# A change to a kernel

A Trainium2 kernel in raw Bass. Each change is traced through the code before it is run; then its result is given, and at the end why.

## The inputs

From the reference program:

~~~python
D_MODEL = 1024
BATCH = 1
SEQ = 4096
DEPTH = 1
N_MEM = 256
D_MIX = D_MODEL
D_GLA = D_MIX // 2
GLA_HEADS = 4
GLA_DK = (D_GLA // 2) // GLA_HEADS
GLA_DV = D_GLA // GLA_HEADS
GLA_RANK = 16
GLA_NORMALIZER = 16.0
CHUNK = 64
D_POOL = D_MIX // 4
POOL_WINDOWS = (2, 4, 8, 16)
POOL_GROUP = D_POOL // len(POOL_WINDOWS)
D_MEM = D_MIX - D_GLA - D_POOL
MEM_HEADS = 4
MEM_DH = D_MEM // MEM_HEADS
EPS = 1e-6
SPLIT_SIZES = (
    GLA_HEADS * GLA_DK,
    GLA_HEADS * GLA_DK,
    D_GLA,
    GLA_RANK,
    D_GLA,
    D_POOL,
    D_POOL,
    D_MEM,
    D_MEM,
)
D_IN = int(sum(SPLIT_SIZES))
SPLIT_IDX = [int(i) for i in np.cumsum(SPLIT_SIZES)[:-1]]
kernel_name = "hybrid_gla_pool_memxattn_block"
_drawn_inputs = setup_inputs
def setup_inputs(seed: int = 0) -> dict:
    key = jax.random.key(seed)
    ks = jax.random.split(key, 14)
    f = jnp.float32
    return {
        "x": jax.random.normal(ks[0], (BATCH, SEQ, D_MODEL), f),
        "mem": jax.random.normal(ks[1], (BATCH, N_MEM, D_MODEL), f),
        "norm_g": 1.0 + 0.02 * jax.random.normal(ks[2], (D_MODEL,), f),
        "w_in": jax.random.normal(ks[3], (D_MODEL, D_IN), f) * D_MODEL ** -0.5,
        "w_gk_up": jax.random.normal(ks[4], (GLA_RANK, GLA_HEADS * GLA_DK), f) * GLA_RANK ** -0.5,
        "b_gk": 0.01 * jax.random.normal(ks[5], (GLA_HEADS * GLA_DK,), f),
        "gla_norm_g": 1.0 + 0.02 * jax.random.normal(ks[6], (GLA_DV,), f),
        "pool_w": jax.random.normal(ks[7], (len(POOL_WINDOWS), POOL_GROUP, POOL_GROUP), f) * POOL_GROUP ** -0.5,
        "pool_scale": 1.0 + 0.02 * jax.random.normal(ks[8], (D_POOL,), f),
        "mem_norm_g": 1.0 + 0.02 * jax.random.normal(ks[9], (D_MODEL,), f),
        "w_mem_kv": jax.random.normal(ks[10], (D_MODEL, 2 * D_MEM), f) * D_MODEL ** -0.5,
        "w_out": jax.random.normal(ks[11], (D_MIX, D_MODEL), f) * D_MIX ** -0.5,
        "final_g": 1.0 + 0.02 * jax.random.normal(ks[12], (D_MODEL,), f),
    }
def setup_inputs(seed=0):
    import zlib
    import numpy as np
    out = dict(_drawn_inputs(seed))
    spreads = {}
    factors = {'norm_g': 3.26,
     'b_gk': 52.401,
     'gla_norm_g': 194.51,
     'pool_scale': 110.64,
     'mem_norm_g': 63.144,
     'final_g': 24.219}
    for name, (base, spread) in spreads.items():
        noise = np.random.default_rng([zlib.crc32(name.encode()), seed]).standard_normal(out[name].shape)
        drawn = base * np.exp(spread * noise) if base else spread * noise
        out[name] = __import__('jax').numpy.asarray(drawn.astype(out[name].dtype))
    for name, factor in factors.items():
        out[name] = (out[name] * factor).astype(out[name].dtype)
    return out
~~~

## The kernel

This version passes the check below. Parts that the changes do not touch are left out, as marked.

~~~python
from contextlib import ExitStack
import numpy as np
import concourse.bass as bass
from concourse import mybir
ALU = mybir.AluOpType
ACT = mybir.ActivationFunctionType
AX = mybir.AxisListType
F32 = mybir.dt.float32
F16 = mybir.dt.float16
I32 = mybir.dt.int32
BF16 = mybir.dt.bfloat16
RMAX = bass.bass_isa.ReduceOp.absmax
P = 128
D = 1024
KT = D // P
TB = 256
NT = TB // P
CHUNK = 64
NC = TB // CHUNK
HEADS = 4
DK = 64
DV = 128
RANK = 16
NPAIR = HEADS // 2
NMEM = 256
MT = NMEM // P
HALO = 16
EPS = 1e-6
NORMALIZER = 16.0
QSCALE = DK ** -0.5
MSCALE = 64 ** -0.5
CQ, CK, CV, CG, CU, CGP, CGM, CQM, CLR = 0, 256, 512, 1024, 1536, 1792, 2048, 2304, 2560
DIN = CLR + RANK
WIDE = CLR
TOP = 14
EXP_MASK = 0x7F800000
SCALE_FIELD = float((127 + TOP + 127) << 23)
INV_FIELD = float(-(TOP << 23))
TINY = 2.0 ** -100
XBITS = 10
MEM_AFTER = 5
EXP_LN = "natural_log_exp_and_others"
O_X, O_XN, O_MIX, O_T, O_U, O_QB = 0, 8192, 16384, 24576, 33024, 35200
O_KD, O_KE, O_V, O_WO, O_GATE = 39296, 41344, 43392, 47488, 80256
O_MHL, O_KAB, O_ST, O_S, O_Y, O_QM, O_END = 88448, 96640, 100736, 104832, 109952, 114048, 116096
O_TAIL = DIN * KT * 4
def hybrid_block(nc, xt, x, memt, w_in, w_ut, w_gk_up, vecs, pool_w, counts, w_mem, w_out, final_g, out):
    NB = xt.shape[0]
    ctx = ExitStack()
    with ctx:
        def sb(name, shape, dt):
            return ctx.enter_context(nc.sbuf_tensor(name, shape, dt))
        def sem(name):
            return ctx.enter_context(nc.semaphore(name))
# ... lines 55 to 59 left out
        ones = sb("ones", [P, P], F32)
# ... lines 61 to 80 left out
        g_in, g_mem, b_gk, g_out = vec[:, 0:8], vec[:, 8:16], vec[:, 16:18], vec[:, 18:26]
        def view(off, shape, dt):
            size = int(np.prod(shape)) * (2 if dt in (F16, BF16) else 4)
            ap = arena[:, off // 4:(off + size) // 4]
            if dt != F32:
                ap = ap.bitcast(dt)
            if len(shape) == 2:
                ap = ap.rearrange("p (a b) -> p a b", b=shape[1])
            if len(shape) == 3:
                ap = ap.rearrange("p (a b c) -> p a b c", b=shape[1], c=shape[2])
            if len(shape) == 4:
                ap = ap.rearrange("p (a b c d) -> p a b c d", b=shape[1], c=shape[2], d=shape[3])
            return ap
# ... lines 94 to 113 left out
        wo = view(O_WO, [2, KT, D], F16)
# ... lines 115 to 119 left out
        S = view(O_S, [NC + 1, NPAIR, P], F32)
        yb = view(O_Y, [D], F32)
        qm = view(O_QM, [NPAIR, TB], F32)
        wraw = view(0, [KT, DIN], F32)
        woraw = view(O_TAIL, [KT, D], F32)
        memb = view(O_TAIL, [KT, NMEM], F32)
# ... lines 126 to 129 left out
        msq = wflat[:, 2304:2304 + KT * NMEM].rearrange("p (a b) -> p a b", a=KT)
        rmem = wflat[:, 4608:4608 + NMEM]
        vraw = wflat[:, 5120:5120 + 512].rearrange("p (a b) -> p a b", a=MT)
        bank = [ctx.enter_context(nc.psum_tensor(f"bank{i}", [P, 512], F32)) for i in range(8)]
        b16 = {i: bank[i][:, :].bitcast(F16) for i in (6, 7)}
        def col(n):
            return sca[:, n:n + 1]
# ... lines 137 to 139 left out
        m_tmp = col(21)
        d_vec, d_mem, d_wut, d_wout, d_x, d_res, d_store = (
            sem(n) for n in ("d_vec", "d_mem", "d_wut", "d_wout", "d_x", "d_res", "d_store"))
        d_w = [sem(f"d_w{k}") for k in range(KT)]
        cleared, built, ident_ok, mem_sq, mem_sum, mem_ms, mem_ln, mem_r, mem_n = (
            sem(n) for n in ("cleared", "built", "ident_ok", "mem_sq", "mem_sum", "mem_ms", "mem_ln", "mem_r", "mem_n"))
        memk_done, memv_done, memk_out, memv_out, fold_done, fold_out = (
            sem(n) for n in ("memk_done", "memv_done", "memk_out", "memv_out", "fold_done", "fold_out"))
        max_in, max_all, prep, hi_w, lo_w, hi_v, hi_o, lo_o, scaled = (
            sem(n) for n in ("max_in", "max_all", "prep", "hi_w", "lo_w", "hi_v", "hi_o", "lo_o", "scaled"))
        low_rank = sem("low_rank")
        pe_lr, pe_q, pe_k, pe_logit, pe_v, pe_p2, pe_out, pe_ket, pe_sc, pe_ms, pe_st, pe_rb, pe_pt, pe_o, pe_msq, pe_pv = (
# ... lines 152 to 167 left out
        def wait_split(eng, k):
            eng.wait_ge(hi_w, k + 1)
            eng.wait_ge(lo_w, k + 1)
        def run_blocks(eng, step, tail):
            step(0, True, False)
            with eng.Fori(1, NB - 1) as i:
                step(i, False, False)
            step(NB - 1, False, True)
            tail(NB)
        @block.sync
        def _(sp):
            sp.dma_start(vec[:, 0:26], vecs).then_inc(d_vec, 16)
            sp.dma_start(cnt[:, :, :], counts).then_inc(d_vec, 16)
            sp.dma_start(up2[0:RANK, :], w_gk_up).then_inc(d_vec, 16)
            sp.dma_start(up2[RANK:2 * RANK, :], w_gk_up).then_inc(d_vec, 16)
            sp.dma_start(fg[:, :], final_g.partition_broadcast(P)).then_inc(d_vec, 16)
            sp.dma_start(memb, memt).then_inc(d_mem, 16)
            sp.dma_start(wmraw, w_mem).then_inc(d_mem, 16)
            sp.dma_start(wut, w_ut).then_inc(d_wut, 16)
            sp.wait_ge(cleared, 1)
            for g in range(4):
                h = g % 2
                sp.dma_start(pwb[64 * h:64 * h + 64, g // 2, 64 * h:64 * h + 64], pool_w[g]).then_inc(d_wut, 16)
            for k in range(KT):
                sp.dma_start(wraw[:, k, 0:CU], w_in[:, k, 0:CU]).then_inc(d_w[k], 16)
                sp.dma_start(wraw[:, k, CGP:DIN], w_in[:, k, CU:DIN - 256]).then_inc(d_w[k], 16)
            sp.wait_ge(memk_done, 1)
            sp.wait_ge(memv_done, 1)
            sp.dma_start(woraw, w_out).then_inc(d_wout, 16)
            wait_split(sp, 0)
            sp.dma_start(xb, xt[0]).then_inc(d_x, 16)
            def outputs(j, t):
                rows = bass.ds(j * TB + t * P, P)
                if isinstance(j, int) and j == 0 and t == 0:
                    sp.wait_ge(lo_o, KT)
                    sp.wait_ge(hi_o, KT)
                else:
                    sp.wait_ge(d_store, (j * NT + t) * 16)
                sp.dma_start(yb, x[rows, :]).then_inc(d_res, 16)
                sp.wait_ge(y_ok, j * NT + t + 1)
                sp.dma_start(out[rows, :], yb).then_inc(d_store, 16)
            def step(i, first, last):
                if not last:
                    sp.wait_ge(x_hi, 2 * (i + 1))
                    sp.wait_ge(x_lo, 2 * (i + 1))
                    sp.dma_start(xb, xt[i + 1] if first else xt[bass.ds(i + 1, 1)].rearrange(
                        "a p k t -> (a p) k t")).then_inc(d_x, 16)
                if not first:
                    for t in range(NT):
                        outputs(i - 1, t)
            def tail(n):
                for t in range(NT):
                    outputs(n - 1, t)
                sp.wait_ge(d_store, 16 * NT * n)
            run_blocks(sp, step, tail)
        @block.tensor
        def _(pe):
            pe.wait_ge(built, 3)
            pe.wait_ge(mem_sum, 3)
            nc.tensor.matmul(bank[0][:, 0:NMEM], ones[:, :], msq[:, 0, :], start=True, stop=True).then_inc(mem_ms, 1)
            pe.wait_ge(d_wut, 16 * 5)
            for k in range(KT):
                for g in range(2):
                    mm = nc.tensor.matmul(bank[4 + k // 2][:, (k % 2) * 256 + g * P:(k % 2) * 256 + g * P + P],
                                          wut[:, g, k * P:(k + 1) * P], pwb[:, g, :], start=True, stop=True)
            mm.then_inc(fold_done, 1)
            pe.wait_ge(mem_n, KT)
            for j in range(2):
                for k in range(KT):
                    mm = nc.tensor.matmul(bank[1][:, j * NMEM:(j + 1) * NMEM], wmraw[:, k, j * P:(j + 1) * P],
                                          memb[:, k, :], start=k == 0, stop=k == KT - 1)
            mm.then_inc(memk_done, 1)
            for j in range(MT):
                for k in range(KT):
                    mm = nc.tensor.matmul(bank[2][:, j * 256:(j + 1) * 256], memb[:, k, j * P:(j + 1) * P],
                                          wmraw[:, k, 256:512], start=k == 0, stop=k == KT - 1)
            mm.then_inc(memv_done, 1)
            def rms_sum(n):
                pe.wait_ge(sq_add, 3 * (n + 1))
                nc.tensor.matmul(bank[3][:, 0:TB], ones[:, :], sq[:, 0, :], start=True, stop=True).then_inc(pe_rb, 1)
            pe.wait_ge(memk_out, 2)
            rms_sum(0)
            def split(ap, tiles, parts):
                last = (tiles - 1, 2)
                for k in range(tiles):
                    for n, (a, b) in enumerate(((0, 0), (0, 1), (1, 0))):
                        lhs, rhs = parts(k, a, b)
                        mm = nc.tensor.matmul(ap, lhs, rhs, start=k == 0 and n == 0, stop=(k, n) == last)
                return mm
            def features(b, c0):
                for j in range(2):
                    c = c0 + j * P
                    mm = split(bank[b][:, j * TB:(j + 1) * TB], KT,
                               lambda k, p, r, c=c: (whl[:, p, k, c:c + P], xn[:, r, k, :]))
                return mm
            def out_proj(j, n):
                t, h = n // 2, n % 2
                if n == 0:
                    pe.wait_ge(m_hi, j + 1)
                    pe.wait_ge(m_lo, j + 1)
                if n >= 2:
                    pe.wait_ge(y_add, 4 * j + n + 3)
                split(bank[h][:, :], KT, lambda k, p, r: (mhl[:, p, k, t * P:(t + 1) * P],
                                                          wo[:, r, k, h * 512:(h + 1) * 512])).then_inc(pe_out, 1)
            def bank_free(i, first, b):
                if first:
                    return
                pe.wait_ge(y_add, 4 * i - 1 + b)
            def step(i, first, last):
# ... lines 277 to 282 left out
                for r in range(2):
                    for k in range(KT):
                        mm = nc.tensor.matmul(bank[0][0:2 * RANK, 0:TB], wlr[:, k, :], xn[:, r, k, :],
                                              start=r == 0 and k == 0, stop=r == 1 and k == KT - 1)
                mm.then_inc(pe_lr, 1)
# ... lines 288 to 291 left out
                for j in range(2):
                    mm = nc.tensor.matmul(bank[3][:, j * TB:(j + 1) * TB], up2[:, j * P:(j + 1) * P],
                                          lrs[0:2 * RANK, :], start=True, stop=True)
                mm.then_inc(pe_logit, 1)
                if not first:
# ... lines 297 to 306 left out
                features(3, CG + 256).then_inc(pe_p2, 1)
                for n, c in enumerate((CU, CGP, CGM, CQM)):
                    if n < 2:
                        pe.wait_ge(v_out, 2 * i + n + 1)
# ... lines 311 to 316 left out
                else:
                    pe.wait_ge(fold_out, 4)
                for t in range(NT):
                    for p in range(NPAIR):
                        n = t * NPAIR + p
                        mm = nc.tensor.transpose(bank[4][:, n * P:(n + 1) * P], ke[:, p, t * P:(t + 1) * P],
                                                 ident[:, :])
                mm.then_inc(pe_ket, 1)
# ... lines 325 to 333 left out
                def mem_scores(n):
                    t, p, b = n // NPAIR, n % NPAIR, 2 + n % 2
                    if n < 2:
                        pe.wait_ge(p2_out, 6 * (i + 1))
                    else:
                        pe.wait_ge(p_exp, 4 * i + n - 1)
                    nc.tensor.matmul(bank[b][:, :], qm[:, p, t * P:(t + 1) * P], kmt[:, p, :, :],
                                     start=True, stop=True).then_inc(pe_ms, 1)
                def state(c, b):
                    t, odd = c // 2, c % 2
                    for p in range(NPAIR):
                        mm = nc.tensor.matmul(bank[b][:, p * 256:(p + 1) * 256], kab[:, odd, t * NPAIR + p, :],
                                              v[:, t, p * 256:(p + 1) * 256], start=True, stop=True)
                    mm.then_inc(pe_st, 1)
                def turn_p(n, b):
                    pe.wait_ge(p_hi, 4 * i + n + 1)
                    pe.wait_ge(p_lo, 4 * i + n + 1)
                    for h in range(2):
                        for m in range(MT):
                            for r in range(2):
                                j = (h * MT + m) * 2 + r
                                mm = nc.tensor.transpose(b16[b][:, j * P:(j + 1) * P],
                                                         phl[n % 2][:, r, h, m * P:(m + 1) * P], ident16[:, :])
                    mm.then_inc(pe_pt, 1)
                def head_out(p, b):
                    for t in range(NT):
                        for h in range(2):
                            nc.tensor.matmul(bank[b][:, h * TB + t * P:h * TB + (t + 1) * P],
                                             v[:, t, (2 * p + h) * DV:(2 * p + h + 1) * DV],
                                             sT[:, t, 2 * p + h, :], start=t == 0 and h == 0, stop=False,
                                             skip_group_check=True)
                    o3 = bank[b][:, :].rearrange("p (h t) -> p h t", h=2)
                    for c in range(NC):
                        mm = nc.tensor.matmul(o3[:, :, c * CHUNK:(c + 1) * CHUNK], S[:, c, p, :],
                                              qb[:, p, :, c * CHUNK:(c + 1) * CHUNK], start=False,
                                              stop=c == NC - 1, skip_group_check=True)
                    mm.then_inc(pe_o, 1)
                def head_ms(p):
                    pe.wait_ge(o_sq, 2 * i + p + 1)
                    nc.tensor.matmul(bank[6 + p][:, :], ones[:, :], osq[p], start=True,
                                     stop=True).then_inc(pe_msq, 1)
                def quarter(n):
                    if not first:
                        if n < 2:
                            pe.wait_ge(p2_out, 6 * i + 3 + n)
                        out_proj(i - 1, n)
# ... lines 380 to 411 left out
                for h in range(HEADS):
                    p, r0 = h // 2, 64 * (h % 2)
                    ps = bank[2][r0:r0 + 64, p * TB:(p + 1) * TB]
                    for m in range(MT):
                        for n, (a, b) in enumerate(((0, 0), (0, 1), (1, 0))):
                            mm = nc.tensor.matmul(ps, vm[:, a, m, h * 64:(h + 1) * 64],
                                                  pt[:, p, ((h % 2) * MT + m) * 2 + b, :],
                                                  start=m == 0 and n == 0, stop=m == MT - 1 and n == 2)
                mm.then_inc(pe_pv, 1)
                quarter(3)
                head_ms(0)
                head_ms(1)
            def tail(n):
                for b in range(4):
                    if b < 2:
                        bank_free(n, False, b)
                    out_proj(n - 1, b)
            run_blocks(pe, step, tail)
        @block.scalar
        def _(act):
            nc.scalar.preload_act_table_set(EXP_LN)
            act.wait_ge(d_mem, 32)
            nc.scalar.activation(msq, memb, ACT.Square).then_inc(mem_sq, 1)
            act.wait_ge(mem_ms, 1)
            act.wait_ge(built, 3)
            nc.scalar.activation(rmem, bank[0][:, 0:NMEM], ACT.Ln, bias=eps[:, 0:1], scale=1.0 / D).then_inc(mem_ln, 1)
            act.wait_ge(mem_ln, 1)
            nc.scalar.activation(rmem, rmem, ACT.Exp, scale=-0.5).then_inc(mem_r, 1)
            act.wait_ge(fold_done, 1)
            for n in range(4):
                nc.scalar.activation(wraw[:, 2 * n:2 * n + 2, CU:CU + 256],
                                     bank[4 + n][:, :].rearrange("p (a b) -> p a b", a=2), ACT.Copy).then_inc(fold_out, 1)
            act.wait_ge(memk_done, 1)
            act.wait_ge(cleared, 2)
            for h in range(2):
                r = slice(64 * h, 64 * h + 64)
                nc.scalar.activation(kmt[r, :, h, :], bank[1][r, :].rearrange("p (a b) -> p a b", a=2),
                                     ACT.Copy).then_inc(memk_out, 1)
            act.wait_ge(memv_done, 1)
            nc.scalar.activation(vraw, bank[2][:, :].rearrange("p (a b) -> p a b", a=MT), ACT.Copy).then_inc(memv_out, 1)
            act.wait_ge(scaled, 2)
            nc.scalar.activation(vm[:, 0, :, :], vraw, ACT.Copy, scale=s_v).then_inc(hi_v, 1)
            def hi_tile(k):
                if k == 4:
                    act.wait_ge(prep, 1)
                nc.scalar.activation(whl[:, 0, k, :], wraw[:, k, 0:WIDE], ACT.Copy, scale=gs[:, k:k + 1]).then_inc(hi_w, 1)
            def squares(n):
                act.wait_ge(d_x, 16 * (n + 1))
                nc.scalar.activation(sq, xb, ACT.Square).then_inc(x_sq, 1)
            def rstd(n):
                act.wait_ge(pe_rb, n + 1)
                nc.scalar.activation(sq[:, 1, :], bank[3][:, 0:TB], ACT.Ln, bias=eps[:, 0:1],
                                     scale=1.0 / D).then_inc(rb_ln, 1)
                act.wait_ge(rb_ln, n + 1)
                nc.scalar.activation(sq[:, 1, :], sq[:, 1, :], ACT.Exp, bias=eps[:, 1:2],
                                     scale=-0.5).then_inc(rb_ok, 1)
            def x_parts(n):
                act.wait_ge(xn_ok, n + 1)
                if not isinstance(n, int) or n:
                    act.wait_ge(pe_pv, n)
                for h in range(2):
                    k = slice(h * KT // 2, (h + 1) * KT // 2)
                    nc.scalar.activation(xn[:, 0, k, :], xb[:, k, :], ACT.Copy).then_inc(x_hi, 1)
            for k in range(5):
                hi_tile(k)
            wait_split(act, 2)
            act.wait_ge(low_rank, 3)
            squares(0)
            for k in range(5, KT):
                hi_tile(k)
            rstd(0)
            x_parts(0)
            act.wait_ge(scaled, 3)
            for k in range(KT):
                nc.scalar.activation(wo[:, 0, k, :], woraw[:, k, :], ACT.Copy, scale=g_out[:, k:k + 1]).then_inc(hi_o, 1)
            def mixed_hi(n):
                act.wait_ge(m_sc, n + 1)
                nc.scalar.activation(mhl[:, 0, :, :], mixed, ACT.Copy, scale=s_m).then_inc(m_hi, 1)
            def norm_y(j, t):
                act.wait_ge(y_add, 4 * (j + 1) + 2 * t + 2)
                act.wait_ge(pe_ms, 4 * (j + 1))
                nc.scalar.activation(junk, yb, ACT.Square, accum_out=ysum[:, 0:1]).then_inc(y_sq, 1)
                act.wait_ge(y_sq, 2 * j + t + 1)
                nc.scalar.activation(yr[:, 1:2], ysum[:, 0:1], ACT.Ln, bias=eps[:, 0:1],
                                     scale=1.0 / D).then_inc(y_ln, 1)
                act.wait_ge(y_ln, 2 * j + t + 1)
                nc.scalar.activation(yr[:, 0:1], yr[:, 1:2], ACT.Exp, scale=-0.5).then_inc(y_r, 1)
            def step(i, first, last):
                act.wait_ge(pe_lr, i + 1)
                if not first:
                    act.wait_ge(mix_g, 2 * i)
                nc.scalar.activation(lrs[0:2 * RANK, :], bank[0][0:2 * RANK, 0:TB], ACT.Copy,
                                     scale=sc_in[0:2 * RANK, :]).then_inc(lr_out, 1)
                act.wait_ge(z_ok, 2 * (i + 1))
                nc.scalar.activation(ta, tm, ACT.Abs).then_inc(abs_ok, 1)
                act.wait_ge(abs_ok, i + 1)
                nc.scalar.activation(ta, ta, ACT.Exp, scale=-1.0).then_inc(expabs, 1)
                act.wait_ge(expabs, i + 1)
                nc.scalar.activation(ta, ta, ACT.Ln, bias=1.0).then_inc(softplus, 1)
                act.wait_ge(b_ok, 2 * (i + 1))
                nc.scalar.activation(te, tb, ACT.Exp, scale=1.0 / NORMALIZER).then_inc(eb_ok, 1)
                nc.scalar.activation(ta, tb, ACT.Exp, scale=-1.0 / NORMALIZER).then_inc(enb_ok, 1)
                act.wait_ge(bl_ok, i + 1)
                nc.scalar.activation(tm, tm, ACT.Exp, scale=1.0 / NORMALIZER).then_inc(ebl_ok, 1)
                for t in range(NT):
                    act.wait_ge(pe_v, 2 * i + t + 1)
                    nc.scalar.activation(v[:, t, :], bank[t][:, :], ACT.Copy, scale=sc_in).then_inc(v_out, 1)
                    if t == 0 and not first:
                        mixed_hi(i - 1)
                if first:
                    act.wait_ge(lo_o, KT)
                    act.wait_ge(hi_o, KT)
                def silu(n, b, g):
                    act.wait_ge(pe_p2, 6 * i + n)
                    nc.scalar.activation(gate[:, g:g + 2, :], bank[b][:, :].rearrange("p (a t) -> p a t", a=2),
                                         ACT.Silu, scale=sc_in).then_inc(p2_out, 1)
                silu(1, 2, 0)
                silu(2, 3, 2)
                act.wait_ge(pe_p2, 6 * i + 3)
                act.wait_ge(halo_ok, i + 1)
                nc.scalar.activation(ub[:, :, HALO:], bank[0][:, :].rearrange("p (a t) -> p a t", a=2), ACT.Copy,
                                     scale=sc_in).then_inc(p2_out, 1)
                silu(4, 1, 4)
                silu(5, 2, 6)
                nc.scalar.preload_act_table_set(EXP_LN)
                act.wait_ge(pe_p2, 6 * i + 6)
                if not first:
                    act.wait_ge(y_sq, 2 * (i - 1))
                nc.scalar.activation(qm, bank[3][:, :].rearrange("p (a t) -> p a t", a=2), ACT.Copy,
                                     scale=sc_in).then_inc(p2_out, 1)
                if not last:
                    if not first:
# ... lines 544 to 546 left out
                if first:
                    act.wait_ge(cleared, 4)
                for odd in range(2):
                    r = slice(64 * odd, 64 * odd + 64)
                    nc.scalar.activation(kab[r, odd, :, :], bank[4][r, :].rearrange("p (a b) -> p a b", b=P),
                                         ACT.Copy).then_inc(ket_out, 1)
                def p_exp_of(n):
                    act.wait_ge(nmax_ok, 4 * i + n + 1)
# ... lines 555 to 560 left out
                    for h in range(2):
                        a = nc.scalar.activation(pr[n % 2][:, h, :], bank[2 + n % 2][:, h * 256:(h + 1) * 256], ACT.Exp,
                                                 bias=nm[:, 2 * n + h:2 * n + h + 1], scale=MSCALE,
                                                 accum_out=psum_p[:, 2 * n + h:2 * n + h + 1])
                    a.then_inc(p_exp, 1)
                def p_hi_of(n):
                    act.wait_ge(pn_ok, 4 * i + n + 1)
                    if n >= 2:
                        act.wait_ge(pe_pt, 4 * i + n - 1)
                    nc.scalar.activation(phl[n % 2][:, 0, :, :], pr[n % 2], ACT.Copy).then_inc(p_hi, 1)
                p_exp_of(0)
                p_exp_of(1)
# ... lines 573 to 588 left out
                for p in range(NPAIR):
                    act.wait_ge(pe_msq, 2 * i + p + 1)
                    nc.scalar.activation(osq[p], bank[6 + p][:, :].rearrange("p (a t) -> p a t", a=2), ACT.Ln,
                                         bias=eps[:, 0:1], scale=1.0 / DV).then_inc(o_ln, 1)
                    act.wait_ge(o_ln, 2 * i + p + 1)
                    nc.scalar.activation(osq[p], osq[p], ACT.Exp, scale=-0.5).then_inc(o_r, 1)
                if not first:
                    norm_y(i - 1, 1)
            def tail(n):
                mixed_hi(n - 1)
                norm_y(n - 1, 0)
                norm_y(n - 1, 1)
            run_blocks(act, step, tail)
        @block.vector
        def _(dve):
            nc.vector.memset(pwb, 0.0).then_inc(cleared, 1)
            nc.vector.memset(kmt[:, :, :, :], 0.0).then_inc(cleared, 1)
            nc.vector.memset(keep[:, :], 1.0).then_inc(gk_ok, 1)
            dve.wait_ge(gk_ok, 1)
            nc.vector.memset(keep[:, 0:TB:CHUNK], 0.0).then_inc(gk_ok, 1)
            dve.wait_ge(d_vec, 16 * 5)
            dve.wait_ge(mem_r, 1)
            for k in range(KT):
                nc.vector.scalar_tensor_tensor(memb[:, k, :], memb[:, k, :], g_mem[:, k:k + 1], rmem,
                                               ALU.mult, ALU.mult).then_inc(mem_n, 1)
            steps = [0]
            def after(ins):
                steps[0] += 1
                ins.then_inc(max_in, 1)
                dve.wait_ge(max_in, steps[0])
            def exponents(src, s, inv):
                after(nc.vector.tensor_scalar(m_tmp, src, TINY, None, ALU.max))
                after(nc.vector.tensor_scalar(e_tmp.bitcast(I32), m_tmp.bitcast(I32), EXP_MASK, None, ALU.bitwise_and))
                nc.vector.tensor_scalar(s.bitcast(I32), e_tmp.bitcast(I32), -1.0, SCALE_FIELD, ALU.mult, ALU.add)
                after(nc.vector.tensor_scalar(inv.bitcast(I32), e_tmp.bitcast(I32), INV_FIELD, None, ALU.add))
            def normalise(n):
                dve.wait_ge(rb_ok, n + 1)
                r = sq[:, 1:2, :].broadcast_to([P, KT, TB])
                nc.vector.tensor_tensor(xb, xb, r, ALU.mult).then_inc(xn_ok, 1)
            dve.wait_ge(fold_out, 4)
            for k in range(KT):
                dve.wait_ge(d_w[k], 32)
                a = nc.vector.tensor_reduce(wmx[:, 0, k:k + 1], wraw[:, k, :], AX.X, ALU.max, apply_absolute_value=True)
                if k == MEM_AFTER:
                    dve.wait_ge(memv_out, 1)
                    after(nc.vector.tensor_reduce(mmax[:, 0:1], vraw, AX.XY, ALU.max, apply_absolute_value=True))
                    nc.vector.tensor_copy(mmax[:, 1:2], mmax[:, 0:1]).then_inc(mmax_ok, 1)
                if k == MEM_AFTER + 1:
                    dve.wait_ge(max_all, 1)
                    exponents(mmax[:, 2:3], s_v, i_v)
                    nc.vector.tensor_copy(mmax[:, 3:4], mmax[:, 2:3]).then_inc(scaled, 1)
            after(a)
            after(nc.vector.tensor_tensor(wmx[:, 0, :], wmx[:, 0, :], g_in, ALU.mult))
            nc.vector.tensor_reduce(mmax[:, 1:2], wmx[:, 0, :], AX.X, ALU.max,
                                    apply_absolute_value=True).then_inc(mmax_ok, 1)
            dve.wait_ge(max_all, 2)
            exponents(mmax[:, 2:3], s_w, i_w)
            nc.vector.tensor_scalar(sc_q, i_w, 2.0 ** -XBITS * QSCALE, None, ALU.mult)
            nc.vector.tensor_scalar(sc_in, i_w, 2.0 ** -XBITS, None, ALU.mult)
            nc.vector.tensor_scalar(gs, g_in, s_w, None, ALU.mult).then_inc(scaled, 1)
            dve.wait_ge(hi_v, 1)
            nc.vector.scalar_tensor_tensor(vm[:, 1, :, :], vraw, s_v, vm[:, 0, :, :], ALU.mult,
                                           ALU.subtract).then_inc(prep, 1)
            dve.wait_ge(scaled, 2)
            for k in range(KT):
                dve.wait_ge(hi_w, k + 1)
                nc.vector.scalar_tensor_tensor(whl[:, 1, k, :], wraw[:, k, 0:WIDE], gs[:, k:k + 1],
                                               whl[:, 0, k, :], ALU.mult, ALU.subtract).then_inc(lo_w, 1)
                if k == KT - 2:
                    normalise(0)
            dve.wait_ge(d_wout, 16)
            for k in range(KT):
                a = nc.vector.tensor_reduce(wmx[:, 1, k:k + 1], woraw[:, k, :], AX.X, ALU.max, apply_absolute_value=True)
            after(a)
            after(nc.vector.tensor_tensor(wmx[:, 1, :], wmx[:, 1, :], g_out, ALU.mult))
            nc.vector.tensor_reduce(mmax[:, 1:2], wmx[:, 1, :], AX.X, ALU.max,
                                    apply_absolute_value=True).then_inc(mmax_ok, 1)
            dve.wait_ge(max_all, 3)
            exponents(mmax[:, 2:3], s_o, i_o)
            after(nc.vector.tensor_scalar(g_out, g_out, s_o, None, ALU.mult))
            nc.vector.tensor_copy(mmax[:, 3:4], mmax[:, 2:3]).then_inc(scaled, 1)
            for k in range(KT):
                dve.wait_ge(hi_o, k + 1)
                nc.vector.scalar_tensor_tensor(wo[:, 1, k, :], woraw[:, k, :], g_out[:, k:k + 1], wo[:, 0, k, :],
                                               ALU.mult, ALU.subtract).then_inc(lo_o, 1)
            def mixed_lo(n):
                dve.wait_ge(m_all, n + 1)
                nc.vector.tensor_scalar(m_tmp, mmax[:, 2:3], TINY, None, ALU.max).then_inc(m_tiny, 1)
                dve.wait_ge(m_tiny, n + 1)
                nc.vector.tensor_scalar(e_tmp.bitcast(I32), m_tmp.bitcast(I32), EXP_MASK, None,
                                        ALU.bitwise_and).then_inc(m_exp, 1)
                dve.wait_ge(m_exp, n + 1)
                nc.vector.tensor_scalar(i_m.bitcast(I32), e_tmp.bitcast(I32), INV_FIELD, None,
                                        ALU.add).then_inc(m_inv, 1)
                nc.vector.tensor_scalar(s_m.bitcast(I32), e_tmp.bitcast(I32), -1.0, SCALE_FIELD, ALU.mult,
                                        ALU.add).then_inc(m_sc, 1)
                dve.wait_ge(m_inv, n + 1)
                nc.vector.tensor_scalar(sc_out, i_m, i_o, None, ALU.mult).then_inc(sc_ok, 1)
                dve.wait_ge(m_hi, n + 1)
                nc.vector.scalar_tensor_tensor(mhl[:, 1, :, :], mixed, s_m, mhl[:, 0, :, :], ALU.mult,
                                               ALU.subtract).then_inc(m_lo, 1)
            def add_rows(j, n):
                t, h = n // 2, n % 2
                if h == 0:
                    dve.wait_ge(d_res, 16 * (NT * j + t + 1))
                dve.wait_ge(sc_ok, j + 1)
                dve.wait_ge(pe_out, 4 * j + n + 1)
                c = slice(h * 512, (h + 1) * 512)
                nc.vector.scalar_tensor_tensor(yb[:, c], bank[h][:, :], sc_out, yb[:, c], ALU.mult,
                                               ALU.add).then_inc(y_add, 1)
            def norm_rows(j, t):
                dve.wait_ge(y_add, 4 * (j + 1) + 2 * t + 2)
                dve.wait_ge(y_r, NT * j + t + 1)
                nc.vector.scalar_tensor_tensor(yb, yb, yr[:, 0:1], fg[:, :], ALU.mult, ALU.mult).then_inc(y_ok, 1)
            for n in range(4):
                nc.vector.memset(nm[:, n:n + 1], 0.0).then_inc(y_add, 1)
            def step(i, first, last):
# ... lines 706 to 712 left out
                dve.wait_ge(z_ok, 2 * (i + 1))
                dve.wait_ge(softplus, i + 1)
                nc.vector.scalar_tensor_tensor(tm, tm, 0.0, ta, ALU.min, ALU.subtract).then_inc(gk_ok, 1)
                dve.wait_ge(gk_ok, i + 3)
                for j in range(2):
                    nc.vector.tensor_tensor_scan(tb[:, j, :], keep[:, :], tm[:, j, :], 0.0, ALU.mult,
                                                 ALU.add).then_inc(b_ok, 1)
                dve.wait_ge(b_ok, 2 * (i + 1))
                b4 = tb.rearrange("p a (c t) -> p (a c) t", t=CHUNK)
                nc.vector.tensor_tensor(tm.rearrange("p a (c t) -> p (a c) t", t=CHUNK),
                                        b4[:, :, CHUNK - 1:CHUNK].broadcast_to([P, 2 * NC, CHUNK]), b4,
                                        ALU.subtract).then_inc(bl_ok, 1)
                dve.wait_ge(eb_ok, i + 1)
                dve.wait_ge(pe_q, i + 1)
                if first:
                    dve.wait_ge(cleared, 5)
                else:
                    dve.wait_ge(pe_o, 2 * i)
                for h in range(2):
                    r = slice(64 * h, 64 * h + 64)
                    nc.vector.scalar_tensor_tensor(qb[r, :, h, :], bank[1][r, :].rearrange("p (a t) -> p a t", a=2),
                                                   sc_q[r, :], te[r, :, :], ALU.mult, ALU.mult).then_inc(q_ok, 1)
                nc.vector.tensor_copy(dec[:, :, :], te[:, :, CHUNK - 1:TB:CHUNK]).then_inc(dec_ok, 1)
                dve.wait_ge(enb_ok, i + 1)
                dve.wait_ge(pe_k, i + 1)
                if not first:
                    dve.wait_ge(pe_msq, 2 * i)
                k3 = bank[2][:, :].rearrange("p (a t) -> p a t", a=2)
                nc.vector.scalar_tensor_tensor(kd, k3, sc_in, ta, ALU.mult, ALU.mult).then_inc(kd_ok, 1)
                dve.wait_ge(ebl_ok, i + 1)
                nc.vector.scalar_tensor_tensor(ke, k3, sc_in, tm, ALU.mult, ALU.mult).then_inc(ke_ok, 1)
                if not first:
                    mixed_lo(i - 1)
                for w, (r, a, s) in enumerate(((0, 0, s2), (64, 0, s4), (0, 1, s2), (64, 1, s4))):
                    dve.wait_ge(w_sum, 4 * (i + 1))
                    dve.wait_ge(halo_ok, i + 2)
                    rr = slice(r, r + 64)
                    inv = 1.0 / (2, 4, 8, 16)[w]
                    if not first:
                        nc.vector.scalar_tensor_tensor(ub[rr, a, HALO:], s[rr, a, HALO:], inv, ub[rr, a, HALO:],
                                                       ALU.mult, ALU.subtract).then_inc(pooled, 1)
                    else:
                        nc.vector.tensor_tensor(s[rr, a, HALO:2 * HALO], s[rr, a, HALO:2 * HALO], cnt[rr, a, :],
                                                ALU.mult).then_inc(cut, 1)
                        nc.vector.scalar_tensor_tensor(ub[rr, a, 2 * HALO:], s[rr, a, 2 * HALO:], inv,
                                                       ub[rr, a, 2 * HALO:], ALU.mult, ALU.subtract)
                        dve.wait_ge(cut, w + 1)
                        nc.vector.tensor_tensor(ub[rr, a, HALO:2 * HALO], s[rr, a, HALO:2 * HALO],
                                                ub[rr, a, HALO:2 * HALO], ALU.subtract).then_inc(pooled, 1)
                mask = causal[:, :].bitcast(I32).unsqueeze(1).broadcast_to([P, 4, P])
                def masked(t):
                    if first:
                        dve.wait_ge(built, 3)
                        dve.wait_ge(cleared, 5)
                    dve.wait_ge(pe_sc, 2 * i + t + 1)
                    nc.vector.memset(idle[:, t:t + 1], 0.0)
                    nc.vector.copy_predicated(sT[:, t, :, :], mask, bank[6 + t][:, :].rearrange("p (a b) -> p a b", b=P)
                                              ).then_inc(sT_ok, 1)
                def mem_max(n):
                    dve.wait_ge(pe_ms, 4 * i + n + 1)
                    nc.vector.tensor_reduce(mx[:, 2 * n:2 * n + 2], bank[2 + n % 2][:, :].rearrange("p (h m) -> p h m", h=2),
                                            AX.X, ALU.max).then_inc(max_ok, 1)
                    dve.wait_ge(max_ok, 4 * i + n + 1)
                    nc.vector.tensor_scalar(nm[:, 2 * n:2 * n + 2], mx[:, 2 * n:2 * n + 2], -MSCALE, None,
                                            ALU.mult).then_inc(nmax_ok, 1)
                def p_norm(n):
                    dve.wait_ge(p_exp, 4 * i + n + 1)
                    nc.vector.reciprocal(rsum[:, 2 * n:2 * n + 2], psum_p[:, 2 * n:2 * n + 2]).then_inc(rs_ok, 1)
                    dve.wait_ge(rs_ok, 4 * i + n + 1)
                    r = rsum[:, 2 * n:2 * n + 2].unsqueeze(2).broadcast_to([P, 2, NMEM])
                    nc.vector.tensor_tensor(pr[n % 2], pr[n % 2], r, ALU.mult).then_inc(pn_ok, 1)
                def state(c, b):
# ... lines 785 to 797 left out
                def pt_copy(n, b):
                    t, p = n // NPAIR, n % NPAIR
                    dve.wait_ge(pe_pt, 4 * i + n + 1)
                    dve.wait_ge(pe_p2, 6 * (i + 1))
                    nc.vector.tensor_copy(pt[:, p, :, t * P:(t + 1) * P],
                                          b16[b].rearrange("p (a b) -> p a b", b=P)).then_inc(pt_out, 1)
                def head(p, b):
                    dve.wait_ge(o_r, 2 * i + p + 1)
                    nc.vector.tensor_tensor(osq[p], osq[p], gate[:, 2 * p:2 * p + 2, :], ALU.mult).then_inc(og_ok, 1)
                    dve.wait_ge(og_ok, 2 * i + p + 1)
                    nc.vector.tensor_tensor(mixed[:, 2 * p:2 * p + 2, :], bank[b][:, :].rearrange("p (a t) -> p a t", a=2),
                                            osq[p], ALU.mult).then_inc(mix_g, 1)
                def rows(n):
                    if not first:
                        add_rows(i - 1, n)
# ... lines 813 to 850 left out
                nc.vector.tensor_reduce(mmax[:, 1:2], mixed, AX.XY, ALU.max,
                                        apply_absolute_value=True).then_inc(mmax_ok, 1)
                if not first:
                    norm_rows(i - 1, 1)
            def tail(n):
                mixed_lo(n - 1)
                for t in range(NT):
                    add_rows(n - 1, 2 * t)
                    add_rows(n - 1, 2 * t + 1)
                    norm_rows(n - 1, t)
# ... lines 861 to 863 left out
        def _(pool):
            nc.gpsimd.memset(ones[:, :], 1.0).then_inc(built, 1)
            nc.gpsimd.memset(eps[:, 0:1], EPS)
            nc.gpsimd.memset(eps[:, 1:2], float(np.log(2.0 ** XBITS)))
# ... lines 868 to 874 left out
            pool.wait_ge(ident_ok, 4)
            nc.gpsimd.memset(causal[0:64, 64:128], 0.0).then_inc(built, 1)
            nc.gpsimd.tensor_copy(ident16[:, :], ident[:, :]).then_inc(built, 1)
            def fold_rows(buf, n0, signal):
                for n, half in enumerate((4, 2, 1)):
                    if n:
                        pool.wait_ge(signal, n0 + n)
                    nc.gpsimd.tensor_tensor(buf[:, 0:half, :], buf[:, 0:half, :], buf[:, half:2 * half, :],
                                            ALU.add).then_inc(signal, 1)
            def x_lo_of(n):
                for h in range(2):
                    k = slice(h * KT // 2, (h + 1) * KT // 2)
                    pool.wait_ge(x_hi, 2 * n + h + 1)
                    nc.gpsimd.tensor_tensor(xn[:, 1, k, :], xb[:, k, :], xn[:, 0, k, :],
                                            ALU.subtract).then_inc(x_lo, 1)
            pool.wait_ge(mem_sq, 1)
            fold_rows(msq, 0, mem_sum)
            for n in range(3):
                pool.wait_ge(mmax_ok, n + 1)
                nc.gpsimd.partition_all_reduce(mmax[:, 2:3], mmax[:, 1:2], P, RMAX).then_inc(max_all, 1)
                if n == 1:
                    pool.wait_ge(scaled, 2)
                    lr = wraw[:, :, CLR:DIN]
                    nc.gpsimd.tensor_tensor(lr, lr, gs.unsqueeze(2).broadcast_to([P, KT, RANK]),
# ... lines 899 to 901 left out
                    pool.wait_ge(low_rank, 2)
                    nc.gpsimd.tensor_tensor(wlr[:, :, RANK:], lr, wlr[:, :, 0:RANK], ALU.subtract).then_inc(low_rank, 1)
                    pool.wait_ge(x_sq, 1)
                    fold_rows(sq, 0, sq_add)
                    x_lo_of(0)
            wait_split(pool, KT - 1)
            nc.gpsimd.memset(ub[:, :, 0:HALO], 0.0).then_inc(halo_ok, 1)
            nc.gpsimd.memset(qb, 0.0).then_inc(cleared, 1)
            pool.wait_ge(hi_o, KT)
            pool.wait_ge(lo_o, KT)
            nc.gpsimd.memset(kab, 0.0).then_inc(cleared, 1)
            nc.gpsimd.memset(sT, 0.0).then_inc(cleared, 1)
            nc.gpsimd.memset(S[:, 0, :, :], 0.0).then_inc(s_carry, 1)
            def p_lo_of(i, n):
                pool.wait_ge(p_hi, 4 * i + n + 1)
                nc.gpsimd.tensor_tensor(phl[n % 2][:, 1, :, :], pr[n % 2], phl[n % 2][:, 0, :, :],
                                        ALU.subtract).then_inc(p_lo, 1)
            def step(i, first, last):
                L = HALO + TB
# ... lines 921 to 945 left out
def kernel(**inputs):
# ... lines 947 to 949 left out
    T = a["x"].shape[1]
    def tiled(w):
        return np.ascontiguousarray(w.reshape(-1, P, w.shape[1]).transpose(1, 0, 2))
    def column(g):
        return g.reshape(-1, P).T
# ... lines 955 to 978 left out
    args = [nc.dram_tensor(f"in_{n}", x.shape, mybir.dt.from_np(x.dtype), kind="ExternalInput").ap()
            for n, x in arrays.items()]
    out = nc.dram_tensor("out", (T, D), F32, kind="ExternalOutput").ap()
# ... lines 982 to 985 left out
~~~

## The check

Each version is built for the chip and then run in the instruction-level simulator with its race detector on. The run must end, and the outputs must be finite and agree with the reference within bounds. A version can fail by a data race, a semaphore race, a deadlock, NaN or inf, wrong values, a read of memory that it has not written, or a refusal by the build. The simulator fills memory that was never written with NaN and refuses most reads of bytes that still belong to an earlier tile.

## Change 1, to the kernel above

~~~diff
--- before.py
+++ after.py
@@ -222,15 +222,15 @@
             run_blocks(sp, step, tail)
         @block.tensor
         def _(pe):
-            pe.wait_ge(built, 3)
-            pe.wait_ge(mem_sum, 3)
-            nc.tensor.matmul(bank[0][:, 0:NMEM], ones[:, :], msq[:, 0, :], start=True, stop=True).then_inc(mem_ms, 1)
             pe.wait_ge(d_wut, 16 * 5)
             for k in range(KT):
                 for g in range(2):
                     mm = nc.tensor.matmul(bank[4 + k // 2][:, (k % 2) * 256 + g * P:(k % 2) * 256 + g * P + P],
                                           wut[:, g, k * P:(k + 1) * P], pwb[:, g, :], start=True, stop=True)
             mm.then_inc(fold_done, 1)
+            pe.wait_ge(built, 3)
+            pe.wait_ge(mem_sum, 3)
+            nc.tensor.matmul(bank[0][:, 0:NMEM], ones[:, :], msq[:, 0, :], start=True, stop=True).then_inc(mem_ms, 1)
             pe.wait_ge(mem_n, KT)
             for j in range(2):
                 for k in range(KT):
@@ -432,15 +432,15 @@
             nc.scalar.preload_act_table_set(EXP_LN)
             act.wait_ge(d_mem, 32)
             nc.scalar.activation(msq, memb, ACT.Square).then_inc(mem_sq, 1)
+            act.wait_ge(fold_done, 1)
+            for n in range(4):
+                nc.scalar.activation(wraw[:, 2 * n:2 * n + 2, CU:CU + 256],
+                                     bank[4 + n][:, :].rearrange("p (a b) -> p a b", a=2), ACT.Copy).then_inc(fold_out, 1)
             act.wait_ge(mem_ms, 1)
             act.wait_ge(built, 3)
             nc.scalar.activation(rmem, bank[0][:, 0:NMEM], ACT.Ln, bias=eps[:, 0:1], scale=1.0 / D).then_inc(mem_ln, 1)
             act.wait_ge(mem_ln, 1)
             nc.scalar.activation(rmem, rmem, ACT.Exp, scale=-0.5).then_inc(mem_r, 1)
-            act.wait_ge(fold_done, 1)
-            for n in range(4):
-                nc.scalar.activation(wraw[:, 2 * n:2 * n + 2, CU:CU + 256],
-                                     bank[4 + n][:, :].rearrange("p (a b) -> p a b", a=2), ACT.Copy).then_inc(fold_out, 1)
             act.wait_ge(memk_done, 1)
             act.wait_ge(cleared, 2)
             for h in range(2):
@@ -481,9 +481,6 @@
                 hi_tile(k)
             rstd(0)
             x_parts(0)
-            act.wait_ge(scaled, 3)
-            for k in range(KT):
-                nc.scalar.activation(wo[:, 0, k, :], woraw[:, k, :], ACT.Copy, scale=g_out[:, k:k + 1]).then_inc(hi_o, 1)
             def mixed_hi(n):
                 act.wait_ge(m_sc, n + 1)
                 nc.scalar.activation(mhl[:, 0, :, :], mixed, ACT.Copy, scale=s_m).then_inc(m_hi, 1)
@@ -513,6 +510,11 @@
                 nc.scalar.activation(ta, tb, ACT.Exp, scale=-1.0 / NORMALIZER).then_inc(enb_ok, 1)
                 act.wait_ge(bl_ok, i + 1)
                 nc.scalar.activation(tm, tm, ACT.Exp, scale=1.0 / NORMALIZER).then_inc(ebl_ok, 1)
+                if first:
+                    act.wait_ge(scaled, 3)
+                    for k in range(KT):
+                        nc.scalar.activation(wo[:, 0, k, :], woraw[:, k, :], ACT.Copy,
+                                             scale=g_out[:, k:k + 1]).then_inc(hi_o, 1)
                 for t in range(NT):
                     act.wait_ge(pe_v, 2 * i + t + 1)
                     nc.scalar.activation(v[:, t, :], bank[t][:, :], ACT.Copy, scale=sc_in).then_inc(v_out, 1)
@@ -606,11 +608,6 @@
             nc.vector.memset(keep[:, :], 1.0).then_inc(gk_ok, 1)
             dve.wait_ge(gk_ok, 1)
             nc.vector.memset(keep[:, 0:TB:CHUNK], 0.0).then_inc(gk_ok, 1)
-            dve.wait_ge(d_vec, 16 * 5)
-            dve.wait_ge(mem_r, 1)
-            for k in range(KT):
-                nc.vector.scalar_tensor_tensor(memb[:, k, :], memb[:, k, :], g_mem[:, k:k + 1], rmem,
-                                               ALU.mult, ALU.mult).then_inc(mem_n, 1)
             steps = [0]
             def after(ins):
                 steps[0] += 1
@@ -625,8 +622,14 @@
                 dve.wait_ge(rb_ok, n + 1)
                 r = sq[:, 1:2, :].broadcast_to([P, KT, TB])
                 nc.vector.tensor_tensor(xb, xb, r, ALU.mult).then_inc(xn_ok, 1)
+            dve.wait_ge(d_vec, 16 * 5)
             dve.wait_ge(fold_out, 4)
             for k in range(KT):
+                if k == 1:
+                    dve.wait_ge(mem_r, 1)
+                    for m in range(KT):
+                        nc.vector.scalar_tensor_tensor(memb[:, m, :], memb[:, m, :], g_mem[:, m:m + 1], rmem,
+                                                       ALU.mult, ALU.mult).then_inc(mem_n, 1)
                 dve.wait_ge(d_w[k], 32)
                 a = nc.vector.tensor_reduce(wmx[:, 0, k:k + 1], wraw[:, k, :], AX.X, ALU.max, apply_absolute_value=True)
                 if k == MEM_AFTER:
@@ -667,10 +670,6 @@
             exponents(mmax[:, 2:3], s_o, i_o)
             after(nc.vector.tensor_scalar(g_out, g_out, s_o, None, ALU.mult))
             nc.vector.tensor_copy(mmax[:, 3:4], mmax[:, 2:3]).then_inc(scaled, 1)
-            for k in range(KT):
-                dve.wait_ge(hi_o, k + 1)
-                nc.vector.scalar_tensor_tensor(wo[:, 1, k, :], woraw[:, k, :], g_out[:, k:k + 1], wo[:, 0, k, :],
-                                               ALU.mult, ALU.subtract).then_inc(lo_o, 1)
             def mixed_lo(n):
                 dve.wait_ge(m_all, n + 1)
                 nc.vector.tensor_scalar(m_tmp, mmax[:, 2:3], TINY, None, ALU.max).then_inc(m_tiny, 1)
@@ -741,6 +740,11 @@
                 nc.vector.scalar_tensor_tensor(kd, k3, sc_in, ta, ALU.mult, ALU.mult).then_inc(kd_ok, 1)
                 dve.wait_ge(ebl_ok, i + 1)
                 nc.vector.scalar_tensor_tensor(ke, k3, sc_in, tm, ALU.mult, ALU.mult).then_inc(ke_ok, 1)
+                if first:
+                    for k in range(KT):
+                        dve.wait_ge(hi_o, k + 1)
+                        nc.vector.scalar_tensor_tensor(wo[:, 1, k, :], woraw[:, k, :], g_out[:, k:k + 1],
+                                                       wo[:, 0, k, :], ALU.mult, ALU.subtract).then_inc(lo_o, 1)
                 if not first:
                     mixed_lo(i - 1)
                 for w, (r, a, s) in enumerate(((0, 0, s2), (64, 0, s4), (0, 1, s2), (64, 1, s4))):
~~~

### Trace

1. The diff, hunk by hunk.
 - Tensor: the fold matmuls (banks 4 to 7, `wut`, `pwb`, `fold_done`) move ahead of the `ones`/`msq` matmul (bank 0, `mem_ms`) and its waits on `built` and `mem_sum`.
 - Scalar setup: the four copies from banks 4 to 7 into `wraw[..., CU:CU+256]` (`fold_out`) move ahead of the `rmem` Ln and Exp.
 - Scalar: the `wo[:, 0]` loop and `wait_ge(scaled, 3)` leave the setup (`hi_o`).
 - Scalar step 0: that loop reappears after the `ebl_ok` activation, before the `v` copies.
 - Vector setup: the `memb` scaling (`mem_n`) and its two waits are removed.
 - Vector setup: `d_vec` is now waited on before `fold_out`, and the `memb` scaling runs inside the max loop at k == 1.
 - Vector setup: the `wo[:, 1]` loop (`lo_o`) is removed.
 - Vector step 0: that loop reappears after the `ke` write.

2. Fold on the tensor queue. It reads `wut` and `pwb`, and `pe.wait_ge(d_wut, 16 * 5)` covers one `wut` DMA plus four `pool_w` DMAs, 80 in all. The zeros of `pwb` precede those DMAs through `sp.wait_ge(cleared, 1)`. It uses no `ones`, so `built` is not needed yet. The `ones` matmul keeps both of its own waits. Nothing is lost here.

3. Fold copies on the scalar queue. `fold_done` is incremented by the last matmul, and the Trainium skill states that matmuls complete in program order, so one increment covers all 16. The destination is columns 1536 to 1791 of each `wraw` tile. The DMAs write 0:1536 and 1792:2576, which are disjoint. `memb` begins at `O_TAIL` = 2576 * 8 * 4 = 82432 bytes, exactly where `wraw` ends. The placement of `wut` and `wflat` is in omitted lines and is not guessed. Does a circular wait appear? Fold needs only DMAs and `cleared` 1, and `mem_ms` then needs the pool's `mem_sum`, which needs only `mem_sq`, already issued. No cycle.

4. `memb` scaling at k == 1. Trip k = 0: the vector engine passes `d_vec` 80, `fold_out` 4, `d_w[0]` 32 and reduces tile 0. Trip k = 1: it waits `mem_r` 1, then issues eight scalings, so `mem_n` reaches 8. The scalar engine reaches `mem_r` with no vector work outstanding. Trips 2 to 4 only reduce. At k = 5, `memv_out` 1 needs `memv_done`, which needs `mem_n` 8, already issued. At k = 6, `max_all` 1 needs the pool after `mmax_ok` 1. At k = 7 the reduction only waits for its weights. The `memb` read is ordered after its DMA by `d_mem`, `mem_sq` and the chain to `mem_r`. `g_mem` is covered by `d_vec`. This hunk closes.

5. `wo[:, 0]` in step 0. The old wait `scaled, 3` moves with the loop. Before it the scalar engine waits for `z_ok`, `b_ok` and `bl_ok`, which the vector engine gives after its setup. `scaled` 3 comes from that same setup, after the exponents of `s_o`, so `g_out` is ready. `wo` spans bytes 47488 to 80256, inside old `wraw`. All vector reads of `wraw` for `lo_w` precede the chain that leads to `scaled` 3, and the scalar engine earlier waited for `low_rank, 3`, which covers the pool's read of the low-rank columns. Eight activations bring `hi_o` to 8. They need no vector work from after the `bl_ok` instruction.

6. Who else waits for `lo_o`? Printed waits: sync `sp.wait_ge(lo_o, KT)` in `outputs(0, 0)`, scalar `act.wait_ge(lo_o, KT)` before the gates, and pool `pool.wait_ge(lo_o, KT)` in its setup. `woraw` covers 82432 to 115200, which overlaps gate, mhl, kab, st, S, yb and part of qm, so these waits guard its reuse. The question is whether any of them stands in front of something that the vector engine needs before its new `lo_o` loop.

7. Pool order after `wait_split(pool, KT - 1)`: memset of `ub` halo (`halo_ok`), memset `qb` (`cleared`), `pool.wait_ge(hi_o, KT)`, `pool.wait_ge(lo_o, KT)`, memset `kab` (`cleared`), memset `sT` (`cleared`). Counting `cleared`: the vector engine gives 1 (`pwb`) and 2 (`kmt`); the pool gives 3 (`qb`), 4 (`kab`) and 5 (`sT`). The scalar wait `cleared, 4` before `kab` agrees with this count. Therefore values 4 and 5 exist only once `lo_o` is 8.

8. Vector order in step 0, from the printed lines: scan, `bl_ok`, `dve.wait_ge(eb_ok, i + 1)`, `dve.wait_ge(pe_q, i + 1)`, then `if first: dve.wait_ge(cleared, 5)`, then the two `qb` writes, `dec`, `kd`, `ke`, and only then the relocated loop that increments `lo_o`. With i = 0:
 - vector stands at `cleared >= 5`, with `cleared` at most 3 and `lo_o` at 0;
 - pool stands at `lo_o >= 8`, ahead of the memsets that would give 4 and 5.
 In the earlier placement the `lo_o` loop came in the vector setup, ahead of this wait, so 8 was reached and the pool went on. Here neither can proceed.

9. Could another instruction break the cycle? The only printed `lo_o` increment is the relocated loop. An omitted vector line inside `step` (706 to 712) lies before this wait, and the pool's omitted lines 921 to 945 come after its wait for `lo_o`, so the pool never reaches them. Omitted lines 868 to 874 belong to the construction of `ident` and `causal`, waited through `ident_ok`. Were an extra `cleared` increment hidden there, the waits 1, 2 and 4 would no longer name the memsets they guard. Nothing printed suggests one.

10. Does the vector engine even get to `cleared, 5`? `z_ok` and `softplus` lie in front of it. `z_ok`'s producer is in the omitted part. If any part of it sat with the pool's step, the stall would only come sooner, since the pool is blocked before its step. Either way the run stops.

11. The rest then follows: scalar finishes `ebl_ok` and its eight `hi_o` copies, may do the `v` copies, and stops at its own `act.wait_ge(lo_o, KT)`. Tensor stops on work that needs `q_ok` or the gates. Sync stops on later block semaphores. No timeout-free path exists.

12. Is an earlier fault met before the stall? The moved operands keep their engines, shapes and dtypes, so no operand rule changes. The two setup moves were closed in steps 2 to 4, and `wo[:, 0]` in step 5; the `wo[:, 1]` loop never runs. The forecast is a hang that is certain on every schedule: vector waits for `cleared` 5, pool waits for `lo_o` 8, and each holds what the other needs.

Verdict before the run: it deadlocks (chance of passing: 2 in 100).

### Result

The version deadlocked.

~~~text
DeadlockException: Deadlock detected!
simulate(): machine quiescent with 49 timeline(s) still parked — deadlock:
  core 0 I-100: parked on SemWait { wait: SyncWait { sync_type: semaphore, id: 174, ant_name: Some("x_hi"), wait_mode: sem_ge_reg, wait_value: None, wait_reg: Some("SP_tmp_97") }, receive_overhead_ns: 0 }
  core 0 I-2417: parked on SemWait { wait: SyncWait { sync_type: semaphore, id: 144, ant_name: Some("pe_v"), wait_mode: sem_ge_imm, wait_value: Some(2), wait_reg: None }, receive_overhead_ns: 8 }
  core 0 I-2877: parked on SemWait { wait: SyncWait { sync_type: semaphore, id: 115, ant_name: Some("cleared"), wait_mode: sem_ge_imm, wait_value: Some(5), wait_reg: None }, receive_overhead_ns: 7 }
  core 0 I-3488: parked on SemWait { wait: SyncWait { sync_type: semaphore, id: 137, ant_name: Some("lo_o"), wait_mode: sem_ge_imm, wait_value: Some(8), wait_reg: None }, receive_overhead_ns: 35 }
[cut]
~~~

## Trying a fix

Step 8 found this cycle. I-2877, parked at `cleared` 5, is the vector wait before `qb`; I-3488, parked at `lo_o` 8, is the pool's. Only count 3, the `qb` memset, is needed there; `masked` keeps its own wait for 5, so the moved loop stays.

~~~diff
--- before.py
+++ after.py
@@ -725,5 +725,5 @@
                 dve.wait_ge(pe_q, i + 1)
                 if first:
-                    dve.wait_ge(cleared, 5)
+                    dve.wait_ge(cleared, 3)
                 else:
                     dve.wait_ge(pe_o, 2 * i)
~~~

The pool gives `cleared` 3 before it waits for `lo_o`, and `hi_o` comes before the scalar engine's `v` copies, so the vector loop can reach `lo_o` 8. Increments 4 and 5 follow 3 on the pool, so the lower wait is ordered. `sT` stays guarded in `masked`, `kab` by the scalar wait. The remaining risk is a dependency in left-out lines, or a race among the other moves that the hang hid; both look small. Chance of passing: 88 in 100.

The patched version passed the check.

The run confirms that the wait for 3 lets Vector reach the relocated loop, and that no hidden fault trips the check; the patched version was not run on a chip. The patch cures the fault: the `qb` memset is still awaited, and no printed overlap or part of the change is given up. Another place, not run: the `lo_o` loop directly ahead of the old wait, since its `hi_o` needs nothing of Vector's after `bl_ok`.

## Why change 1 failed

The rule comes from the code: two queues hang when each waits ahead of the increment that the other needs. Before the change, the loop in Vector's setup came ahead of Vector's wait for `cleared` 5, so Pool could go on to its last memsets. A chip would hang too (not run); the Trainium skill's page on debugging hangs names an unsatisfiable set of semaphore waits as a usual cause.

The trace in hindsight. The forecast was right. Steps 7 and 8 decided it, and their values recount correctly.

Step 11 is false where it says that Scalar "stops at its own `act.wait_ge(lo_o, KT)`": the message parks a wait on `pe_v` at 2, the Scalar wait for t = 1 of the `v` copies, ahead of that line. Why `pe_v` stays below 2 lies in left-out lines.

Step 10's open doubt about `z_ok` is settled: Vector did reach the wait for `cleared` 5. Step 9 inferred that no left-out line breaks the cycle; the two parked waits bear that out. Step 11's words on Tensor rest on left-out lines, and the cut message does not show them.

To carry over. When a loop that increments a semaphore moves later on its queue, list every wait it now stands behind, and check whether the engine that satisfies that wait is itself waiting for the loop's semaphore, directly or through other engines. With a counter shared by several memsets, work out which memset each value stands for.
